# A change to a kernel

A Trainium2 kernel in raw Bass. Each change is traced through the code before it is run; then its result is given, and at the end why.

## The inputs

From the reference program:

~~~python
D_MODEL = 1024
BATCH = 1
SEQ = 512
DEPTH = 2
D_RNN = 1024
RNN_BLOCKS = 16
RNN_BLOCK = D_RNN // RNN_BLOCKS
CONV_WIDTH = 4
LRU_C = 8.0
N_HEADS = 16
QK_NOPE = 64
QK_ROPE = 32
V_HEAD = 64
Q_LORA = 384
KV_LORA = 256
ROPE_THETA = 10000.0
Q_BLOCK = 128
D_MIX = N_HEADS * V_HEAD
IN_WIDTH = 2 * D_RNN + Q_LORA + KV_LORA + QK_ROPE + 2 * D_MIX
D_FF = 3 * D_MODEL
FFN_CONV_WIDTH = 3
ALPHA = (2 * DEPTH) ** 0.25
BETA = (8 * DEPTH) ** -0.25
EPS = 1e-6
NEG_INF = -1e30
N_MIXERS = 4
GROUP_WIDTH = D_MODEL // N_MIXERS
HEAD_DIM = 64
N_GROUP_HEADS = GROUP_WIDTH // HEAD_DIM
D_FF_2 = 4 * D_MODEL
N_MOD = 6
RMS_EPS = 1e-6
NEG_INF_2 = -1e30
ROPE_THETA_2 = 500000.0
ROPE_DIM = HEAD_DIM // 4
CONV_WIDTH_2 = 3
CMP_BLOCK = 32
CMP_STRIDE = 16
CMP_HIDDEN = 2 * HEAD_DIM
SLC_BLOCK = 64
N_SLC = 16
N_INIT_BLOCKS = 1
N_LOCAL_BLOCKS = 2
FORCE_BONUS = 1e4
WINDOW = 512
N_BRANCH = 3
GLA_DK = HEAD_DIM // 2
GLA_DV = HEAD_DIM
GLA_RANK = 16
GLA_TAU = 16.0
GLA_CHUNK = 64
GMLP_CHUNK = 128
def setup_inputs(seed=0):
    out = dict(first_inputs(seed))
    for name, value in second_inputs(seed + 1).items():
        if name != "x":
            out[name + "_2"] = value
    return out
def setup_inputs(seed=0):
    import zlib
    import numpy as np
    out = dict(_drawn_inputs(seed))
    spreads = {}
    factors = {'conv_b': 2.677,
     'gx_b': 8.0,
     'ga_b': 30.78,
     'q_norm_g': 8.0,
     'kv_norm_g': 8.0,
     'ffn_conv_b': 5.001,
     'cmp_pos_2': 2.969}
    for name, (base, spread) in spreads.items():
        noise = np.random.default_rng([zlib.crc32(name.encode()), seed]).standard_normal(out[name].shape)
        drawn = base * np.exp(spread * noise) if base else spread * noise
        out[name] = __import__('jax').numpy.asarray(drawn.astype(out[name].dtype))
    for name, factor in factors.items():
        out[name] = (out[name] * factor).astype(out[name].dtype)
    return out
~~~

## The kernel

This version passes the check below. Parts that the changes do not touch are left out, as marked.

~~~python
from contextlib import ExitStack, contextmanager
import numpy as np
import concourse.bass as bass
from concourse import mybir
F32 = mybir.dt.float32
F32R = mybir.dt.float32r
BF16 = mybir.dt.bfloat16
I32 = mybir.dt.int32
ALU = mybir.AluOpType
ACT = mybir.ActivationFunctionType
AX = mybir.AxisListType
P = 128
S = 512
D = 1024
DEPTH = 2
TT = S // P
KD = D // P
# ... lines 18 to 25 left out
KF = D_FF // P
# ... lines 27 to 35 left out
GW = D // 4
HD = 64
GH = 4
KF2 = 4 * D // P
N_MOD = 6
CONV2 = 3
CMP, STRIDE = 32, 16
# ... lines 43 to 97 left out
        self.eng, self.own, self.count = eng, own, {}
    def go(self, ins, sem=None, n=1):
        sem = sem if sem is not None else self.own
        ins.then_inc(sem, n)
        key = id(sem)
        self.count[key] = self.count.get(key, 0) + n
        return self.count[key]
    def __call__(self, ins, sem=None, n=1):
        sem = sem if sem is not None else self.own
# ... lines 107 to 110 left out
    def sem(name):
        h = nc.alloc_semaphore(f"{name}_{nc.next_id()}")
        made.append(h)
        return h
    with ExitStack() as mem:
        def sb(name, shape, dt=F32):
            return mem.enter_context(nc.sbuf_tensor(f"{name}_{nc.next_id()}", shape, dt))
# ... lines 118 to 123 left out
class RingMemory:
    def __init__(self, sb, width=KD * P):
        self.raw = sb("raw", [P, WeightRing.RAW, width])
# ... lines 127 to 132 stand in the diff
    RAW, SPLIT = 3, 3
    def __init__(self, sem, memory):
        self.memory, self.start, self.ready = memory, memory.start, memory.ready
        self.arrived = [sem(f"raw_arrived{i}") for i in range(self.RAW)]
        self.hi_ready, self.lo_ready, self.used = sem("w_hi_ready"), sem("w_lo_ready"), sem("w_used")
    def raw(self, i):
        return self.memory.raw[:, (self.start + i) % self.RAW, :]
    def hi(self, i):
        return self.memory.hi[:, (self.start + i) % self.SPLIT, :]
# ... lines 142 to 145 left out
    def load(self, sp, i, pieces):
        if i < self.ready:
            return
        if i - self.RAW >= self.ready:
            sp.wait_ge(self.lo_ready, i - self.RAW - self.ready + 1)
        for view, src in pieces:
            sp.dma_start(view(self.raw(i)), src).then_inc(self.arrived[i % self.RAW], 16)
    def split_hi(self, act, i, width, n=1, order=None, arrived=None):
        if i < self.ready:
            return
        act.wait_ge(self.arrived[i % self.RAW], arrived or 16 * n * self.loads(i))
        if i >= self.SPLIT:
            act.wait_ge(self.used, i - self.SPLIT + 1)
        pairs = order(self.raw(i), self.hi(i)) if order else [(self.raw(i)[:, 0:width], self.hi(i)[:, 0:width])]
        for a, b in pairs:
            last = act.activation(b, a, ACT.Copy)
        last.then_inc(self.hi_ready, 1)
    def split_lo(self, eng, i, width, order=None):
        if i < self.ready:
            return
        eng.wait_ge(self.hi_ready, i - self.ready + 1)
        if order is None:
            eng.tensor_tensor(self.lo(i)[:, 0:width], self.raw(i)[:, 0:width], self.hi(i)[:, 0:width].bitcast(F32),
                              ALU.subtract).then_inc(self.lo_ready, 1)
            return
        for (a, b), (_, c) in zip(order(self.raw(i), self.hi(i)), order(self.raw(i), self.lo(i))):
            last = eng.tensor_tensor(c, a, b.bitcast(F32), ALU.subtract)
        last.then_inc(self.lo_ready, 1)
# ... lines 174 to 182 left out
def conv(dve, do, out, src, taps, bias, last_sem=None):
# ... lines 184 to 186 left out
    else:
        do(dve.tensor_scalar(out, src, taps[-1], bias, ALU.mult, ALU.add))
    for back in range(1, n):
# ... lines 190 to 196 stand in the diff
        dims = "n" if len(v.shape) == 3 else ""
        layers = [v[layer].rearrange(f"{dims} (k p) -> ({dims} k) p", p=P) for layer in range(v.shape[0])]
        rows = sum(src.shape[0] for src in layers)
# ... lines 200 to 203 left out
        for src in layers:
            sources.append((src, len(groups) - 1, at, src.shape[0]))
# ... lines 206 to 211 stand in the diff
        pos_i = sb("pos_i", [P, 2, S], I32)
        ang = sb("ang", [P, 4, S])
        tmp = sb("tmp", [P, S])
# ... lines 215 to 217 left out
        with nc.Block() as block:
            @block.sync
            def _(sp):
                sp.dma_start(m.table[:, :], table).then_inc(small_in, 16)
                sp.dma_start(pos_i[:, 0, :], positions[0, :].partition_broadcast(P)).then_inc(small_in, 16)
                sp.dma_start(pos_i[:, 1, :], positions_2[0, :].partition_broadcast(P)).then_inc(small_in, 16)
                for t in range(TT):
                    sp.dma_start(m.x[:, t, :], x[0, t * P:(t + 1) * P, :]).then_inc(x_in, 16)
# ... lines 226 to 236 stand in the diff
                pe.wait_ge(x_in, 16 * TT)
                for t in range(TT):
                    turn_tile(pe, m, m.x[:, t, :], t).then_inc(turned, 1)
# ... lines 240 to 244 left out
            def _(act):
                for t in range(TT):
                    act.wait_ge(turned, t + 1)
                    for half in range(2):
                        act.activation(features(m.xt_hi, t, half), banks(t, half), ACT.Copy).then_inc(hi_ready, 1)
                act.wait_ge(angles, 1)
                do = Steps(act, act_done)
# ... lines 252 to 257 stand in the diff
            def _(dve):
# ... lines 259 to 290 left out
def turn_tile(pe, m, src, t):
    for k in range(KD):
        last = pe.transpose(m.ps[:, 2 * t + k // 4, (k % 4) * P:(k % 4 + 1) * P], src[:, k * P:(k + 1) * P], m.ident)
    return last
# ... lines 295 to 317 stand in the diff
    def __init__(self, m, l, sem, sb, memory, weight, kt, act_in, following, act_scale=1.0):
        self.act_scale, self.act_in_ready = act_scale, None
        self.m, self.l, self.weight, self.kt, self.act_in, self.following = m, l, weight, kt, act_in, following
        self.ring = WeightRing(sem, memory)
# ... lines 322 to 331 left out
        for i, src in enumerate(self.following):
            self.ring.load(sp, self.kt + i, [src])
    def scalar(self, act):
        for k in range(self.chunks):
            self.ring.split_hi(act, k, D)
            if self.act_in is not None and k < self.kt:
                if k >= WeightRing.SPLIT:
                    act.wait_ge(self.ring.used, k - WeightRing.SPLIT + 1)
                if self.act_in_ready is not None:
                    act.wait_ge(self.act_in_ready, k // 2 + 1)
                act.activation(self.a_hi[:, k % WeightRing.SPLIT, :], self.act_in[:, k, :], ACT.Copy,
                               scale=self.act_scale)\
                    .then_inc(self.a_hi_ready, 1)
# ... lines 345 to 354 stand in the diff
                dve.tensor_tensor(self.a_lo[:, n, :], self.act_in[:, k, :], self.a_hi[:, n, :].bitcast(F32),
                                  ALU.subtract).then_inc(self.a_lo_ready, 1)
            else:
                dve.scalar_tensor_tensor(out=self.a_lo[:, n, :], in0=self.act_in[:, k, :], scalar=self.act_scale,
                                         in1=self.a_hi[:, n, :].bitcast(F32), op0=ALU.mult,
                                         op1=ALU.subtract).then_inc(self.a_lo_ready, 1)
    def tensor(self, pe):
        m, kt = self.m, self.kt
# ... lines 363 to 384 left out
def product_and_layer_norm(nc, m, l, memory, weight, kt, gain, bias, act_in=None, following=(), act_scale=1.0):
    with stage(nc) as (sem, sb):
        product = TokenProduct(m, l, sem, sb, memory, weight, kt, act_in, following, act_scale)
        own_dve, own_act, stats, root_ready, rows_in, inverted, scaled, normed, turned, hi_ready = (
            sem(n) for n in ("own_dve", "own_act", "stats", "root_ready", "rows_in", "inverted", "scaled", "normed",
                             "turned", "hi_ready"))
# ... lines 391 to 393 left out
        r = sb("root", [P, TT])
        features = lambda v, t, half: v[:, 4 * half:4 * half + 4, t * P:(t + 1) * P]
        banks = lambda t, half: m.ps[:, 2 * t + half, :].rearrange("p (k c) -> p k c", k=4)
        with nc.Block() as block:
# ... lines 398 to 416 left out
            def _(act):
                product.scalar(act)
                do = Steps(act, own_act)
                def hi(t):
                    act.wait_ge(turned, t + 1)
                    for half in range(2):
                        do.go(act.activation(features(m.xt_hi, t, half), banks(t, half), ACT.Copy), hi_ready)
                for t in range(TT):
# ... lines 425 to 428 left out
                    if t:
                        hi(t - 1)
# ... lines 431 to 437 stand in the diff
                        dve.wait_ge(hi_ready, 2 * t + half + 1)
                        do.go(dve.tensor_tensor(features(m.xt_lo, t, half), banks(t, half),
# ... lines 440 to 457 left out
class GroupNorms:
    def __init__(self, m, l, sem, sb, merged):
        self.m, self.l, self.merged = m, l, merged
# ... lines 461 to 473 stand in the diff
                act.wait_ge(self.summed, k - 1)
            do.go(act.activation(self.sq[:, k % 2, :], self.merged[:, k, :], ACT.Square), self.squared)
# ... lines 476 to 478 left out
    def tensor(self, pe):
        for k in range(KD):
            pe.wait_ge(self.squared, k + 1)
# ... lines 482 to 498 stand in the diff
        product = TokenProduct(m, l, sem, sb, memory, weight, kt, act_in, following)
        own_dve, own_act, root_ready, added, root_2_ready, normed, turned = (
            sem(n) for n in ("own_dve", "own_act", "root_ready", "added", "root_2_ready", "normed", "turned"))
        if groups:
            group_norms = GroupNorms(m, l, sem, sb, act_in)
            product.act_in_ready = group_norms.normed
        sums = sb("square_sums", [P, 2, TT])
        tmp = sb("scaled", [P, 2, D])
# ... lines 507 to 513 stand in the diff
            def _(sp):
# ... lines 515 to 548 left out
            @block.vector
# ... lines 550 to 557 stand in the diff
                        dve.wait_ge(root_ready, t + 1)
# ... lines 559 to 569 left out
def modulated_turn(nc, m, l, memory, first_tiles, room):
    C = m.cols3[:, l, :]
# ... lines 572 to 580 stand in the diff
        affine = TurnedAffine(m, sem, m.in_gain[:, 0, :], m.mod[:, 0:KD], turned, room[0])
        with nc.Block() as block:
# ... lines 583 to 601 left out
            def _(pe):
# ... lines 603 to 614 stand in the diff
                do(dve.tensor_tensor(m.mod[:, :], m.mod_sum[:, l, :], C[:, BM:BM + N_MOD * KD], ALU.add))
# ... lines 616 to 621 left out
                for t in range(TT):
                    s = sums[:, t:t + 1]
                    dve.wait_ge(summed, t + 1)
# ... lines 625 to 640 stand in the diff
def tiles_ahead(w, l, columns=(0, P, 2 * P)):
    return [(tile_view, tile_weights(w, l, c)) for c in columns]
# ... lines 643 to 646 left out
def tile_product(pe, m, ring, i, out, cols=P):
    w_hi, w_lo = (tile_view(v) for v in ring.slot(i))
    for k in range(KD):
        last = matmul3(pe, out, (w_hi[:, k, 0:cols], w_lo[:, k, 0:cols]), (m.xt_hi[:, k, :], m.xt_lo[:, k, :]),
                       k == 0, k == KD - 1)
    return last
def in_projection(nc, m, l, memory, w_in, gx_w, ga_w, yr, tb, mult, lat, kpe):
    C = m.cols1[:, l, :]
# ... lines 655 to 660 left out
    tiles = [("x", j, j * P) for j in range(KR)] + [("lat", j, LAT0 + j * P) for j in range(KQ + KKV)] \
# ... lines 662 to 664 left out
    BANKS = 4
    emptied = []
    for i, (kind, _, _) in enumerate(tiles):
        emptied.append(sum((k in on_act) == (kind in on_act) for k, _, _ in tiles[:i + 1]))
    with stage(nc) as (sem, sb):
        ring = WeightRing(sem, memory)
# ... lines 671 to 676 left out
        squared, summed, rooted, lat_ready, lat_hi = (sem("lat_" + n) for n in ("squared", "summed", "rooted", "ready",
                                                                                "hi"))
# ... lines 679 to 683 left out
        sq, root = th[:, 0, 0:2, :], th[:, 1, 0:2, :]
# ... lines 685 to 862 left out
        ring = WeightRing(sem, RingMemory(sb, HG * QK * KQ))
        own_dve, own_act, out_ready, dve_emptied, act_emptied, spread, roped, v_ready, v_out = (
            sem(n) for n in ("own_dve", "own_act", "out_ready", "dve_emptied", "act_emptied", "spread", "roped",
                             "v_ready", "v_out"))
# ... lines 867 to 971 left out
def attention(nc, m, heads, scale, finish, loads=()):
    with stage(nc) as (sem, sb):
        loaded = sem("loaded")
        scored, peaked, exped, normed, turned, copied, valued, finished, own_dve = (
            sem(n) for n in ("scored", "peaked", "exped", "normed", "turned", "copied", "valued", "finished",
                             "own_dve"))
        SCORES, PROBS, TURNED = 4, 8, 3
        LAG_TURN, LAG_COPY, LAG_VALUES = 4, 5, 6
# ... lines 980 to 982 left out
        U = len(heads) * TT
        with nc.Block() as block:
# ... lines 985 to 991 left out
            def _(pe):
# ... lines 993 to 1019 left out
                for u in range(U + LAG_VALUES):
# ... lines 1021 to 1024 left out
                    if 0 <= u - LAG_VALUES < U:
                        values(u - LAG_VALUES)
# ... lines 1027 to 1033 stand in the diff
                        do(dve.tensor_reduce(st[:, 3, u % 8:u % 8 + 1], m.ps[:, u % SCORES, 0:n], AX.X, ALU.max))
# ... lines 1035 to 1037 left out
                    if 0 <= v < U:
                        n = (v % TT + 1) * P
                        dve.wait_ge(exped, v + 1)
# ... lines 1041 to 1047 stand in the diff
                        finish(dve, do, h, m.ps[:, 6 + h % 2, :], finished)
# ... lines 1049 to 1067 left out
def conv_up(nc, m, l, memory, w_up, w_mod, hid, following):
    tap = lambda n, j: m.cols2[:, l, 2 * KF * n + j:2 * KF * n + j + 1]
    with stage(nc) as (sem, sb):
        ring = WeightRing(sem, memory)
        memory.leave(2 * KF, len(following))
        own, conved, gelued, emptied, mod_used, mod_summed, mod_copied = (
            sem(n) for n in ("own", "conved", "gelued", "emptied", "mod_used", "mod_summed", "mod_copied"))
# ... lines 1075 to 1078 left out
        acc = sb("mod_acc", [P, N_MOD * D])
# ... lines 1080 to 1085 stand in the diff
            def _(sp):
# ... lines 1087 to 1103 left out
            def _(pe):
                for i in range(TILES):
                    ring.wait_split(pe, i)
# ... lines 1107 to 1116 stand in the diff
                do = Steps(dve, own)
# ... lines 1118 to 1154 left out
def relu_up(nc, m, l, memory, w_up, hid, following):
    with stage(nc) as (sem, sb):
        ring = WeightRing(sem, memory)
# ... lines 1158 to 1160 left out
        BANKS = 6
# ... lines 1162 to 1194 left out
FM_TILES = [[(0, i * P, P)] for i in range(9)] \
# ... lines 1196 to 1199 left out
TM = 2 * HD + 2 * GW
def in_projection_2(nc, m, l, memory, w_in, fm, tm, merged, qr, kz, vd, gates):
    C = m.cols3[:, l, :]
    TILES, A, BANKS = len(FM_TILES), 2 * HD + GW, 6
    FIRST_GATE = FM["small"] + 1
    rows = lambda i: FM_TILES[i][-1][0] + FM_TILES[i][-1][2]
    narrow = lambda v, i: tile_view(v)[:, :, 0:rows(i)] if i < TILES else v[:, 0:TM]
    order = lambda raw, out, i: [(narrow(raw, i), narrow(out, i))]
# ... lines 1208 to 1213 stand in the diff
        a = sb("a", [P, 2, S])
# ... lines 1215 to 1220 left out
        with nc.Block() as block:
# ... lines 1222 to 1235 left out
            def _(act):
# ... lines 1237 to 1248 left out
                for t in range(TT):
                    act.activation(tm[:, t, 0:A], m.ps[:, t, 0:A], ACT.Copy).then_inc(values_out, 1)
            @block.tensor
            def _(pe):
                for i in range(TILES):
                    ring.wait_split(pe, i)
# ... lines 1255 to 1264 stand in the diff
                                  start=True, stop=True).then_inc(spread, 1)
                for k in range(KD):
                    ring.wait_split(pe, TILES + k)
                    if k == 0:
                        pe.wait_ge(emptied, TILES)
# ... lines 1270 to 1278 left out
            def _(dve):
# ... lines 1280 to 1293 left out
                            do(dve.tensor_tensor(kz[half, n - 2, r, :], a[half, 0, :], a[half, 1, :], ALU.add))
# ... lines 1295 to 1300 stand in the diff
                        rotate(i - FM["q"], i)
# ... lines 1302 to 1332 left out
def pooled_linear_and_gmlp(nc, m, l, weights, fm, tm, gates, merged):
    C = m.cols3[:, l, :]
    GB = 6
    scale = HD ** -0.5
# ... lines 1337 to 1340 left out
    with stage(nc) as (sem, sb):
        own, own_act = sem("own"), sem("own_act")
# ... lines 1343 to 1360 left out
        hid = sb("cmp_hidden", [P, 2, 32])
# ... lines 1362 to 1389 left out
        with nc.Block() as block:
# ... lines 1391 to 1407 left out
            def _(pe):
                def gla_kv(n):
# ... lines 1410 to 1413 left out
                    pe.matmul(m.ps[:, GLA_KV + n % 2, 0:GW], klz[:, n % 2, n // 2, :],
                              tm[:, n // 2, 2 * HD:2 * HD + GW], start=True, stop=True).then_inc(gla_kv_done, 1)
                pe.matmul(m.ps[:, GLA_GATE, :], gw2[DK:DK + RANK, :], fm[DK:DK + RANK, FM["small"], :], start=True,
                          stop=True).then_inc(gla_gate_done, 1)
                pe.transpose(m.ps[:, CMP_POS, 0:CMP], pos[:, :], m.ident[0:CMP, 0:CMP]).then_inc(cmp_pos_turned, 1)
                for g in range(GH):
                    last = pe.transpose(m.ps[:, MLP_WS, g * P:(g + 1) * P], w[:, g, :], m.ident)
                last.then_inc(mlp_turned, 1)
                pe.wait_ge(cmp_z_ready, 1)
                for j in range(2):
                    rows = slice(j * HD, (j + 1) * HD)
                    for r1 in range(CMP):
                        last = pe.matmul(m.ps[:, CMP_HID + j, 0:N], w1[rows, r1, :], z[rows, :, r1],
                                         start=(r1 == 0), stop=(r1 == CMP - 1))
                last.then_inc(cmp_hid_done, 1)
                pe.wait_ge(gla_scaled, 1)
                for t in range(TT):
                    last = pe.transpose(m.ps[:, GLA_KL, t * P:(t + 1) * P], qk[:, 2, t * P:(t + 1) * P], m.ident)
# ... lines 1432 to 1503 left out
            def _(act):
# ... lines 1505 to 1513 left out
                do.go(act.activation(e[:, 0, :], b[:, 1, :], ACT.Exp), gla_exp_ready)
                do.go(act.activation(e[:, 3, :], b[:, 0, :], ACT.Exp), gla_exp_ready)
                act.wait_ge(mlp_summed, 1)
                do.go(act.activation(vst[:, 1, :], vst[:, 1, :], ACT.Sqrt, scale=1.0 / HD, bias=m.eps[:, 0:1]), mlp_rooted)
                act.wait_ge(cmp_hid_done, 1)
                do.go(act.activation(th[:, :, 0:N], m.ps[:, CMP_HID:CMP_HID + 2, 0:N],
                                     ACT.Tanh, scale=0.5), cmp_tanh)
                for j in range(2):
                    do.go(act.activation(la[:, 1 + j, :], fm[:, FM["lg"] + j, :], ACT.Tanh, scale=0.5), gla_silu)
# ... lines 1523 to 1537 left out
            def _(dve):
# ... lines 1539 to 1644 left out
                for j in range(2):
                    dve.wait_ge(gla_rooted, j + 1)
                    do(dve.reciprocal(r[:, j, :], r[:, j, :]))
                    do(dve.scalar_tensor_tensor(out=r[:, j, :], in0=r[:, j, :], scalar=0.5, in1=la[:, 1 + j, :],
# ... lines 1649 to 1654 stand in the diff
        yr, tb, mult = hid[:, 0:KR, :], hid[:, KR:KR + KD, :], hid[:, KR + KD:2 * KR + KD, :]
        with ExitStack() as mixer:
            sbm = lambda name, shape, dt=F32: mixer.enter_context(nc.sbuf_tensor(f"{name}_{nc.next_id()}", shape, dt))
            kpe = sbm("k_pe", [P, S])
            with ExitStack() as projection:
# ... lines 1660 to 1666 stand in the diff
            tmp = mult[:, 6, :]
            for first in (0, HALF):
                mla_heads(nc, m, l, first, HALF // HG, a["w_uq"], a["w_ukv"], kpe, q_all, k_all, v_all, mult)
                def finish(dve, do, h, out, sem):
                    half, tile = slice(64 * (h % 2), 64 * (h % 2) + 64), (first + h) // 2
                    do(dve.scalar_tensor_tensor(out=tmp[half, :], in0=tb[half, tile, :], scalar=1.0, in1=out[half, :],
                                                op0=ALU.add, op1=ALU.mult))
# ... lines 1674 to 1685 stand in the diff
        hid = sb("hidden", [P, KF2, S])
        FMN = len(FM_TILES)
        merged, fm, gates = hid[:, 0:KD, :], hid[:, KD:KD + FMN, :], hid[:, KD + FMN:KD + FMN + 6, :]
        with ExitStack() as mixers:
            sbm = lambda name, shape, dt=F32: mixers.enter_context(nc.sbuf_tensor(f"{name}_{nc.next_id()}", shape, dt))
            tm = sbm("token_major", [P, TT, TM])
            with ExitStack() as nsa:
                sbn = lambda name, shape, dt=F32: nsa.enter_context(nc.sbuf_tensor(f"{name}_{nc.next_id()}", shape, dt))
                small = lambda name, shape: mixers.enter_context(
                    nc.sbuf_tensor(f"{name}_{nc.next_id()}", shape, F32, side="right"))
# ... lines 1696 to 1716 left out
        memory = RingMemory(sb)
# ... lines 1718 to 1724 stand in the diff
def turned_activations(nc, m):
    with nc.sbuf_tensor(f"xt_hi_{nc.next_id()}", [P, KD, S], F32R, side="right") as hi, \
            nc.sbuf_tensor(f"xt_lo_{nc.next_id()}", [P, KD, S], F32R, side="right") as lo:
        m.xt_hi, m.xt_lo = hi, lo
# ... lines 1729 to 1731 left out
def program(nc, a, table, where, out):
    m = Memory()
    with ExitStack() as ctx:
        def sb(name, shape, dt=F32):
            return ctx.enter_context(nc.sbuf_tensor(name, shape, dt))
        m.ps = ctx.enter_context(nc.psum_tensor("ps", [P, 8, S], F32))
        m.x = sb("x_tokens", [P, TT, D])
        m.table = sb("table", [P, table.shape[1]])
        part = lambda name: m.table[:, where[name][0]:where[name][0] + where[name][1]]
        m.ident, m.causal, m.upper, m.chunk, m.halves, m.pick = (
            part(name) for name in ("ident", "causal", "upper", "chunk", "halves", "pick"))
        m.cmp_add, m.cmp_mul, m.freq1, m.freq2, m.state_mask = (
            part(name) for name in ("cmp_add", "cmp_mul", "freq1", "freq2", "state"))
        m.ones, m.eps = sb("ones", [P, P]), sb("eps", [P, 1])
# ... lines 1746 to 1749 left out
        first = ctx.enter_context(ExitStack())
# ... lines 1751 to 1754 left out
        vectors = [(m.cond_raw[:, :, :], a["c_2"])]
        for cols, names in ((m.cols1, ("conv_w", "conv_b", "gx_b", "ga_b", "lru_lambda", "q_norm_g", "kv_norm_g")),
# ... lines 1757 to 1759 left out
            for name in names:
                v = a[name]
                parts = [v[:, n] for n in range(v.shape[1])] if name == "ffn_conv_w" else [v]
                for part_ in parts:
                    n = int(np.prod(part_.shape[1:])) // P
# ... lines 1765 to 1771 stand in the diff
        m.mod, m.in_gain, m.out_gain, m.gain_rows = sb("mod", [P, N_MOD * KD]), sb("in_gain", [P, 2, KD]), \
            sb("out_gain", [P, 2, KD]), sb("gain_rows", [P, 2, D])
# ... lines 1774 to 1787 left out
    table, where = constants()
# ... lines 1789 to 1798 left out
~~~

## The check

Each version is built for the chip and then run in the instruction-level simulator with its race detector on. The run must end, and the outputs must be finite and agree with the reference within bounds. A version can fail by a data race, a semaphore race, a deadlock, NaN or inf, wrong values, a read of memory that it has not written, or a refusal by the build. The simulator fills memory that was never written with NaN and refuses most reads of bytes that still belong to an earlier tile.

## Change 1, to the kernel above

~~~diff
--- before.py
+++ after.py
@@ -127,6 +127,9 @@
         self.hi = sb("w_hi", [P, WeightRing.SPLIT, width], F32R)
         self.lo = sb("w_lo", [P, WeightRing.SPLIT, width], F32R)
         self.start, self.ready = 0, 0
+    def begin(self, start, ready):
+        self.start, self.ready = start, ready
+        return self
     def leave(self, chunks, ahead):
         self.start, self.ready = (self.start + chunks) % WeightRing.RAW, ahead
 class WeightRing:
@@ -190,7 +193,7 @@
         ins = dve.scalar_tensor_tensor(out=out[:, back:], in0=src[:, :S - back], scalar=taps[n - 1 - back],
                                        in1=out[:, back:], op0=ALU.mult, op1=ALU.add)
         do(ins, last_sem if back == n - 1 else None)
-def start_up(nc, m, x, positions, positions_2, table, vectors):
+def start_up(nc, m, x, positions, positions_2, table, vectors, memory, first_tiles):
     groups, at = [], P
     sources = []
     for out, v in vectors:
@@ -206,6 +209,7 @@
             at += src.shape[0]
     G = len(groups)
     with stage(nc) as (sem, sb):
+        ring = WeightRing(sem, memory)
         small_in, x_in, vectors_in, cleared, done, angles, act_done, turned, hi_ready, lo_done, columns_turned, \
             columns_out = (sem(n) for n in ("small_in", "x_in", "vectors_in", "cleared", "done", "angles", "act_done",
                                             "turned", "hi_ready", "lo_done", "columns_turned", "columns_out"))
@@ -226,11 +230,15 @@
                 sp.wait_ge(cleared, 1)
                 for src, g, at, rows in sources:
                     sp.dma_start(staged[at:at + rows, g, :], src).then_inc(vectors_in, 16)
+                for i, src in enumerate(first_tiles):
+                    ring.load(sp, i, [src])
             @block.gpsimd
             def _(pool):
                 pool.memset(staged[:, :, :], 0.0).then_inc(cleared, 1)
                 pool.memset(m.ones[:, :], 1.0).then_inc(cleared, 1)
                 pool.memset(m.eps[:, :], EPS).then_inc(cleared, 1)
+                for i in range(len(first_tiles)):
+                    ring.split_lo(pool, i, KD * P)
             @block.tensor
             def _(pe):
                 pe.wait_ge(small_in, 48)
@@ -252,6 +260,8 @@
                 for n, (sin, cos) in enumerate(((m.sin1, m.cos1), (m.sin2, m.cos2))):
                     do(act.activation(sin[:, :], ang[:, 2 * n, :], ACT.Sin))
                     do(act.activation(cos[:, :], ang[:, 2 * n + 1, :], ACT.Sin))
+                for i in range(len(first_tiles)):
+                    ring.split_hi(act, i, KD * P)
                 act.wait_ge(columns_out, G)
                 do(act.activation(m.cond[:, :], m.cond_raw[:, 0, :], ACT.Tanh, scale=0.5))
             @block.vector
@@ -295,23 +305,26 @@
 class TurnedAffine:
     def __init__(self, m, sem, gain, shift, turned, tmp):
         self.m, self.gain, self.shift, self.turned = m, gain, shift, turned
-        self.product_ready, self.hi_ready, self.lo_ready = sem("product_ready"), sem("hi_ready"), sem("lo_ready")
+        self.product_ready, self.hi_ready, self.lo_ready, self.odd_ready = (
+            sem(n) for n in ("product_ready", "hi_ready", "lo_ready", "odd_ready"))
         self.tmp = tmp
     def scalar(self, act):
-        def hi(k):
-            act.wait_ge(self.product_ready, k + 1)
-            act.activation(self.m.xt_hi[:, k, :], self.tmp[:, k, :], ACT.Copy).then_inc(self.hi_ready, 1)
         act.wait_ge(self.turned, TT)
         for k in range(KD):
             banks = self.m.ps[:, k // 4::2, (k % 4) * P:(k % 4 + 1) * P]
             act.activation(self.tmp[:, k, :].rearrange("p (t c) -> p t c", t=TT), banks, ACT.Identity,
                            scale=self.gain[:, k:k + 1], bias=self.shift[:, k:k + 1]).then_inc(self.product_ready, 1)
-            if k:
-                hi(k - 1)
-        hi(KD - 1)
+            if k % 2 == 0:
+                act.wait_ge(self.product_ready, k + 1)
+                act.activation(self.m.xt_hi[:, k, :], self.tmp[:, k, :], ACT.Copy).then_inc(self.hi_ready, 1)
     def vector(self, dve):
         for k in range(KD):
-            dve.wait_ge(self.hi_ready, k + 1)
+            if k % 2 == 0:
+                dve.wait_ge(self.hi_ready, k // 2 + 1)
+            else:
+                dve.wait_ge(self.product_ready, k + 1)
+                dve.tensor_copy(self.m.xt_hi[:, k, :], self.tmp[:, k, :]).then_inc(self.odd_ready, 1)
+                dve.wait_ge(self.odd_ready, k // 2 + 1)
             dve.tensor_tensor(self.m.xt_lo[:, k, :], self.tmp[:, k, :], self.m.xt_hi[:, k, :].bitcast(F32),
                               ALU.subtract).then_inc(self.lo_ready, 1)
 class TokenProduct:
@@ -345,10 +358,8 @@
     def gpsimd(self, pool):
         for k in range(self.chunks):
             self.ring.split_lo(pool, k, D)
-    def vector(self, dve):
-        if self.act_in is None:
-            return
-        for k in range(self.kt):
+    def vector(self, dve, tiles):
+        for k in tiles:
             n = k % WeightRing.SPLIT
             dve.wait_ge(self.a_hi_ready, k + 1)
             if self.act_scale == 1.0:
@@ -431,7 +442,7 @@
                 hi(TT - 1)
             @block.vector
             def _(dve):
-                product.vector(dve)
+                product.vector(dve, range(kt))
                 do = Steps(dve, own_dve)
                 def lo(t):
                     for half in range(2):
@@ -461,13 +472,11 @@
         self.squared, self.summed, self.rooted, self.normed = (
             sem(n) for n in ("group_squared", "group_summed", "group_rooted", "group_normed"))
         self.sq = sb("group_squares", [P, 2, S])
-        self.root = sb("group_root", [P, 2, S])
+        self.root = sb("group_root", [P, KD // 2, S])
     def scalar(self, act, do):
         def root(g):
-            if g >= 2:
-                act.wait_ge(self.normed, g - 1)
             act.wait_ge(self.summed, 2 * g + 2)
-            do.go(act.activation(self.root[:, g % 2, :], self.m.ps[:, g, :], ACT.Sqrt, scale=1.0 / GW,
+            do.go(act.activation(self.root[:, g, :], self.m.ps[:, g, :], ACT.Sqrt, scale=1.0 / GW,
                                  bias=self.m.eps[:, 0:1]), self.rooted)
         for k in range(KD):
             if k >= 2:
@@ -482,17 +491,16 @@
             pe.matmul(self.m.ps[:, k // 2, :], self.m.ones[:, :], self.sq[:, k % 2, :], start=(k % 2 == 0),
                       stop=(k % 2 == 1)).then_inc(self.summed, 1)
         pe.wait_ge(self.rooted, KD // 2)
-    def vector(self, dve, do):
+    def vector(self, dve, do, g):
         GG = 7
         C = self.m.cols3[:, self.l, :]
-        for g in range(KD // 2):
-            dve.wait_ge(self.rooted, g + 1)
-            r = self.root[:, g % 2, :]
-            do(dve.reciprocal(r, r))
-            for k in (2 * g, 2 * g + 1):
-                t = self.merged[:, k, :]
-                do(dve.scalar_tensor_tensor(out=t, in0=t, scalar=C[:, GG + k:GG + k + 1], in1=r, op0=ALU.mult,
-                                            op1=ALU.mult), self.normed if k % 2 else None)
+        dve.wait_ge(self.rooted, g + 1)
+        r = self.root[:, g, :]
+        do(dve.reciprocal(r, r))
+        for k in (2 * g, 2 * g + 1):
+            t = self.merged[:, k, :]
+            do(dve.scalar_tensor_tensor(out=t, in0=t, scalar=C[:, GG + k:GG + k + 1], in1=r, op0=ALU.mult,
+                                        op1=ALU.mult), self.normed if k % 2 else None)
 def product_and_rms_norm(nc, m, l, memory, weight, kt, gain_rows, act_in=None, following=(), turn_by=None,
                          groups=False):
     with stage(nc) as (sem, sb):
@@ -507,7 +515,7 @@
         if turn_by:
             gain, shift, room = turn_by
             xn = room[:, KD:2 * KD, :].rearrange("p (t k) s -> p t (k s)", t=TT)
-            squares = sb("squares", [P, 2, D])
+            squares = room[:, 2 * KD:2 * KD + 4, :].rearrange("p (t k) s -> p t (k s)", t=2)
             affine = TurnedAffine(m, sem, gain, shift, turned, room[:, 0:KD, :])
         with nc.Block() as block:
             @block.sync
@@ -550,8 +558,13 @@
             def _(dve):
                 do = Steps(dve, own_dve)
                 if groups:
-                    group_norms.vector(dve, do)
-                product.vector(dve)
+                    group_norms.vector(dve, do, 0)
+                    for g in range(KD // 2):
+                        if g + 1 < KD // 2:
+                            group_norms.vector(dve, do, g + 1)
+                        product.vector(dve, range(2 * g, 2 * g + 2))
+                else:
+                    product.vector(dve, range(kt))
                 for t in range(TT + 1):
                     if t < TT:
                         xt, s = m.x[:, t, :], sums[:, 0, t:t + 1]
@@ -572,9 +585,7 @@
     NG, BM = 15, 47
     with stage(nc) as (sem, sb):
         ring = WeightRing(sem, memory)
-        own, own_act, summed, normed, turned, diag_ready, spread = (
-            sem(n) for n in ("own", "own_act", "summed", "normed", "turned", "diag_ready", "spread"))
-        diag = sb("diag", [P, 2, P])
+        own, own_act, summed, normed, turned = (sem(n) for n in ("own", "own_act", "summed", "normed", "turned"))
         sums = sb("square_sums", [P, TT])
         xn = room[1][:, 0:KD, :].rearrange("p (t k) s -> p t (k s)", t=TT)
         squares = room[1][:, KD:KD + 4, :].rearrange("p (t k) s -> p t (k s)", t=2)
@@ -603,12 +614,6 @@
                 for t in range(TT):
                     pe.wait_ge(normed, t + 1)
                     turn_tile(pe, m, xn[:, t, :], t).then_inc(turned, 1)
-                pe.wait_ge(affine.product_ready, KD)
-                for i in range(2 * KD):
-                    pe.wait_ge(diag_ready, i + 1)
-                    b, c = divmod(i, 4)
-                    pe.matmul(m.ps[:, b, c * P:(c + 1) * P], m.ones[:, :], diag[:, i % 2, :],
-                              start=True, stop=True).then_inc(spread, 1)
             @block.vector
             def _(dve):
                 do = Steps(dve, own)
@@ -625,16 +630,6 @@
                     do(dve.reciprocal(s, s))
                     do(dve.tensor_scalar(xn[:, t, :], m.x[:, t, :], s, None, ALU.mult), normed)
                 affine.vector(dve)
-                for i in range(2 * KD):
-                    n, k = divmod(i, KD)
-                    if i >= 2:
-                        dve.wait_ge(spread, i - 1)
-                    do(dve.tensor_scalar(diag[:, i % 2, :], m.ident, m.out_gain[:, n, k:k + 1], None, ALU.mult),
-                       diag_ready)
-                dve.wait_ge(spread, 2 * KD)
-                for n in range(2):
-                    do(dve.tensor_copy(m.gain_rows[:, n, :],
-                                       m.ps[:, 2 * n:2 * n + 2, :].rearrange("p b c -> p (b c)")))
     memory.leave(0, len(first_tiles))
 def tile_weights(w, l, c0, n=P):
     return w[l, :, c0:c0 + n].rearrange("(k p) c -> p k c", p=P)
@@ -1027,7 +1022,7 @@
             @block.vector
             def _(dve):
                 do = Steps(dve, own_dve)
-                for u in range(U + LAG_VALUES + 2):
+                for u in range(U + LAG_VALUES + 3):
                     if u < U:
                         n = (u % TT + 1) * P
                         dve.wait_ge(scored, u + 1)
@@ -1041,7 +1036,7 @@
                         do(dve.reciprocal(st[:, 2, v % 8:v % 8 + 1], st[:, 1, v % 8:v % 8 + 1]))
                         do.go(dve.tensor_scalar(p[:, v % PROBS, 0:n], p[:, v % PROBS, 0:n], st[:, 2, v % 8:v % 8 + 1],
                                                 None, ALU.mult), normed)
-                    w = u - LAG_VALUES - 1
+                    w = u - LAG_VALUES - 2
                     if w >= 0 and w % TT == TT - 1:
                         h = w // TT
                         dve.wait_ge(valued, (h + 1) * TT)
@@ -1080,6 +1075,7 @@
         BANKS, TILES = 6, 2 * KF
         PARTS = N_MOD * D // MOD_COLS
         CHUNKS = KD * PARTS
+        MOD_SUMS = 4
         LAG = 4
         with nc.Block() as block:
             @block.sync
@@ -1107,10 +1103,13 @@
                     if i >= BANKS:
                         pe.wait_ge(emptied, i - BANKS + 1)
                     tile_product(pe, m, ring, i, m.ps[:, i % BANKS, :]).then_inc(ring.used, 1)
-                pe.wait_ge(mod_used, CHUNKS)
-                for j in range(N_MOD * KD):
-                    last = pe.matmul(m.ps[:, 6, j:j + 1], acc[:, j * P:(j + 1) * P], m.ones[:, 0:1], start=True,
-                                     stop=True)
+                    first = (i - TILES) * MOD_SUMS + N_MOD * KD
+                    if first == 0:
+                        pe.wait_ge(mod_used, CHUNKS)
+                    if first >= 0:
+                        for j in range(first, first + MOD_SUMS):
+                            last = pe.matmul(m.ps[:, 6, j:j + 1], acc[:, j * P:(j + 1) * P], m.ones[:, 0:1],
+                                             start=True, stop=True)
                 last.then_inc(mod_summed, 1)
             @block.vector
             def _(dve):
@@ -1208,6 +1207,10 @@
     with stage(nc) as (sem, sb):
         ring = WeightRing(sem, memory)
         memory.leave(TILES + KD, 0)
+        diag_ready, gain_spread, gain_out = sem("diag_ready"), sem("gain_spread"), sem("gain_out")
+        diag = sb("diag", [P, 4, P])
+        GAIN_TILES = {0: (0, 0), 1: (0, 4), 6: (1, 0), 7: (1, 4)}
+        GAIN_COPIES = {3: 0, 9: 1}
         emptied, own, own_act, zeroed, tanh, sig_ready, spread, copied, values_out = (
             sem(n) for n in ("emptied", "own", "own_act", "zeroed", "tanh", "sig_ready", "spread", "copied",
                              "values_out"))
@@ -1255,10 +1258,20 @@
                     if i >= BANKS:
                         pe.wait_ge(emptied, i - BANKS + 1)
                     tile_product(pe, m, ring, i, m.ps[0:rows(i), i % BANKS, :], rows(i)).then_inc(ring.used, 1)
+                    if i - 1 in GAIN_TILES:
+                        n, k0 = GAIN_TILES[i - 1]
+                        pe.wait_ge(diag_ready, n * KD + k0 + 4)
+                        if n and k0 == 0:
+                            pe.wait_ge(gain_out, 1)
+                        for k in range(k0, k0 + 4):
+                            last = pe.matmul(m.ps[:, 6 + k // 4, (k % 4) * P:(k % 4 + 1) * P], m.ones[:, :],
+                                             diag[:, k % 4, :], start=True, stop=True)
+                        last.then_inc(gain_spread, 1)
                     g = i - FIRST_GATE
                     if 0 <= g < 6:
                         if g == 0:
                             pe.wait_ge(sig_ready, 1)
+                            pe.wait_ge(gain_out, 2)
                         if g >= 2:
                             pe.wait_ge(copied, g - 1)
                         pe.matmul(m.ps[:, 6 + g % 2, :], m.pick[0:3 * GH, g * P:(g + 1) * P], sig[0:3 * GH, :],
@@ -1295,6 +1308,18 @@
                 for i in range(TILES):
                     dve.wait_ge(ring.used, i + 1)
                     do(dve.tensor_copy(fm[0:rows(i), i, :], m.ps[0:rows(i), i % BANKS, :]), emptied)
+                    if i in GAIN_TILES:
+                        n, k0 = GAIN_TILES[i]
+                        if n or k0:
+                            dve.wait_ge(gain_spread, 2 * n + k0 // 4)
+                        for k in range(k0, k0 + 4):
+                            do.go(dve.tensor_scalar(diag[:, k % 4, :], m.ident, m.out_gain[:, n, k:k + 1], None,
+                                                    ALU.mult), diag_ready)
+                    if i in GAIN_COPIES:
+                        n = GAIN_COPIES[i]
+                        dve.wait_ge(gain_spread, 2 * n + 2)
+                        do.go(dve.tensor_copy(m.gain_rows[:, n, :], m.ps[:, 6:8, :].rearrange("p b c -> p (b c)")),
+                              gain_out)
                     if i in (FM["ac"], FM["ac"] + 1):
                         short_conv(i - FM["ac"])
                     if i in (FM["q"], FM["q"] + 1):
@@ -1649,6 +1674,8 @@
                                                 op0=ALU.mult, op1=ALU.mult))
                     do(dve.tensor_tensor(merged[:, 4 + j, :], m.ps[:, GLA_O + j, :], r[:, j, :], ALU.mult))
 def first_block_layer(nc, m, l, a):
+    right = lambda scope: lambda name, shape, dt=F32: scope.enter_context(
+        nc.sbuf_tensor(f"{name}_{nc.next_id()}", shape, dt, side="right"))
     with ExitStack() as mem:
         sb = lambda name, shape: mem.enter_context(nc.sbuf_tensor(f"{name}_{nc.next_id()}", shape, F32))
         hid = sb("hidden", [P, KF, S])
@@ -1660,7 +1687,8 @@
                 sbp = lambda name, shape, dt=F32: projection.enter_context(
                     nc.sbuf_tensor(f"{name}_{nc.next_id()}", shape, dt))
                 lat = sbp("latents", [P, KQ + KKV, S])
-                in_projection(nc, m, l, RingMemory(sbp), a["w_in"], a["gx_w"], a["ga_w"], yr, tb, mult, lat, kpe)
+                memory = RingMemory(right(projection)).begin(0, 3)
+                in_projection(nc, m, l, memory, a["w_in"], a["gx_w"], a["ga_w"], yr, tb, mult, lat, kpe)
             HALF = HEADS // 2
             q_all, k_all = sbm("q_all", [QK, HALF, S]), sbm("k_all", [QK, HALF, S])
             v_all = sbm("v_all", [P, TT, HALF * V_HEAD])
@@ -1674,12 +1702,13 @@
                     do(dve.tensor_tensor(yr[half, tile, :], yr[half, tile, :], tmp[half, :], ALU.add), sem)
                 values = lambda h: lambda b: v_all[:, b, (h // 2) * P:(h // 2 + 1) * P]
                 attention(nc, m, [(q_all[:, h, :], k_all[:, h, :], values(h)) for h in range(HALF)], MLA_SCALE, finish)
-        memory = RingMemory(lambda name, shape, dt=F32: mem.enter_context(
-            nc.sbuf_tensor(f"{name}_{nc.next_id()}", shape, dt)))
+        end = KD + 2 * KF + KF
+        memory = RingMemory(right(mem)).begin(-end % WeightRing.RAW, 0)
         product_and_layer_norm(nc, m, l, memory, a["w_out"], KD, a["ln1_g"], a["ln1_b"], act_in=yr, act_scale=0.5,
                                following=tiles_ahead(a["w_up"], l, (0, D_FF, P)))
         conv_up(nc, m, l, memory, a["w_up"], a["w_mod_2"], hid, rows_ahead(a["w_down"], l))
-        product_and_layer_norm(nc, m, l, memory, a["w_down"], KF, a["ln2_g"], a["ln2_b"], act_in=hid)
+        product_and_layer_norm(nc, m, l, memory, a["w_down"], KF, a["ln2_g"], a["ln2_b"], act_in=hid,
+                               following=tiles_ahead(a["w_in"], (l + 1) % DEPTH))
 def second_block_layer(nc, m, l, a):
     with ExitStack() as mem:
         sb = lambda name, shape, dt=F32: mem.enter_context(nc.sbuf_tensor(f"{name}_{nc.next_id()}", shape, dt))
@@ -1718,7 +1747,7 @@
         with turned_activations(nc, m):
             product_and_rms_norm(nc, m, l, memory, a["w_o_2"], KD, m.gain_rows[:, 0, :], act_in=merged, groups=True,
                                  following=tiles_ahead(a["w_up_2"], l),
-                                 turn_by=(m.in_gain[:, 1, :], m.mod[:, 3 * KD:4 * KD], hid[:, KD:3 * KD, :]))
+                                 turn_by=(m.in_gain[:, 1, :], m.mod[:, 3 * KD:4 * KD], hid[:, KD:3 * KD + 4, :]))
             relu_up(nc, m, l, memory, a["w_up_2"], hid, rows_ahead(a["w_down_2"], l))
         product_and_rms_norm(nc, m, l, memory, a["w_down_2"], KF2, m.gain_rows[:, 1, :], act_in=hid)
 @contextmanager
@@ -1765,7 +1794,11 @@
                     vectors.append((cols[:, :, at:at + n], part_))
                     at += n
         with turned_activations(nc, m):
-            start_up(nc, m, a["x"], a["positions"], a["positions_2"], table, vectors)
+            with ExitStack() as ahead:
+                memory = RingMemory(lambda name, shape, dt=F32: ahead.enter_context(
+                    nc.sbuf_tensor(name, shape, dt, side="right")))
+                start_up(nc, m, a["x"], a["positions"], a["positions_2"], table, vectors, memory,
+                         tiles_ahead(a["w_in"], 0))
             with nc.Fori(0, DEPTH) as l:
                 first_block_layer(nc, m, l, a)
         first.close()
~~~

### Trace

1. Hunks in order.
- `RingMemory.begin` sets start and ready.
- `start_up` gains a ring, three loads, three splits.
- `TurnedAffine` moves odd k of `xt_hi` to the vector engine, with semaphore `odd_ready`.
- `TokenProduct.vector` takes a range.
- `GroupNorms.root` grows from 2 to 4 slots and loses its `normed` wait; its vector part becomes one group per call.
- `squares` moves into `room`.
- The group norms and a_lo work interleave.
- `modulated_turn` loses `diag` and `gain_rows`; `in_projection_2` gains them in banks 6 and 7.
- Attention's finish moves one unit later.
- `conv_up` spreads its 48 mod sums over tiles.
- The rings of `first_block_layer` go to the right side and carry tiles across stages and loop trips.
- `room` becomes `hid[:, KD:3 * KD + 4, :]`.

2. Ring in `start_up`. start=0, ready=0, so tiles 0, 1, 2 land in slots 0, 1, 2. `load`: i-3 is negative, no wait. `split_hi` waits on `arrived`, `split_lo` on `hi_ready` 1, 2, 3. SP waits only for `cleared`, which the pool raises before its splits. The scalar engine's splits stand before `columns_out`, and no printed producer of `columns_out` needs them. No cycle appears.

3. Do the same bytes reach `in_projection`? The `ahead` ring is allocated on the right side after `xt_hi`/`xt_lo` and closes before `Fori`. The projection ring allocates raw, w_hi, w_lo on the same side, order and width, hence the same addresses; the other printed tensors of this block use the default side. The names differ, but the bytes were written by address. The first three x tiles are columns 0, P, 2P, matching `tiles_ahead`.

4. Ring phase over a trip. end=8+48+24=80, and -80 % 3 = 1. The w_out product runs from start 1 and leaves (1+8)%3=0 with 3 ready. `conv_up` leaves (0+48)%3=0. The w_down product covers 24 and its followers i=24, 25, 26 sit in slots 0, 1, 2. The next trip begins (0, 3). The phase agrees with step 2. The last trip loads w_in[0] unused, harmless.

5. Can `in_projection` overwrite an unread slot with ready=3? Load i=3: 0>=3 is false, so raw slot 0 is refilled; that raw was already split in the prior stage. Load i=6 waits `lo_ready` 1, which is tile 3's split of slot 0. `split_hi` 3 waits `used` 1, so w_hi slot 0 is read first. The left-out lines hold the remaining ring calls; the printed helpers handle ready tiles.

6. Are the ring bytes disturbed between trips? At trip start, hid, kpe and lat are on the left. The projection ring closes before heads and attention, which need no carried tile. The later ring starts with ready 0, so it assumes nothing.

7. `TurnedAffine`. k=0: scalar writes tmp, `product_ready`=1, then xt_hi 0, `hi_ready`=1; vector waits 1. k=1: vector waits `product_ready` 2, copies, `odd_ready`=1, waits 1, subtracts. k=6: `hi_ready` 4. k=7: `product_ready` 8, `odd_ready` 4. The same-engine read after write has its semaphore wait, which the Trainium skill requires on VectorE despite the DRAIN. Both operands are SBUF.

8. Group roots. Slots g=0..3 are written once each by the scalar engine, so the dropped wait guarded only reuse. Vector order: norm 0, norm 1, a_lo 0-1, norm 2, a_lo 2-3, norm 3, a_lo 4-5, a_lo 6-7. Scalar a_hi k waits `normed` k//2+1: for k=2 that is 2, already issued before a_lo 2. a_hi 3 waits `used` 1, which needs a_lo 0, earlier on vector. k=7 needs `normed` 4 and `used` 5 (a_lo 4), both earlier. PE waits `rooted` 4 before the product, and roots need only sums. No cycle. act_in[k] as read by a_lo is ordered through `normed` to `a_hi_ready`.

9. `squares`. room spans hid 8..27; tmp 0:8, xn 8:16, squares 16:20 are disjoint, and 4*512=2048=2*1024. hid has 32 chunks; merged 0..7 is untouched.

10. Gain rows. Vector i=0: `diag_ready` 4. PE i=1: waits 4, bank 6, `gain_spread` 1. Vector i=1: waits 1, then `diag_ready` 8. PE i=2: bank 7, spread 2. Vector i=3: waits 2, copies banks 6-7, `gain_out` 1. Vector i=6: waits 2, ready 12. PE i=7: waits 12 and `gain_out` 1, spread 3. Vector i=7: waits 3, ready 16. PE i=8: spread 4. Vector i=9: waits 4, `gain_out` 2. PE posts `used` i+1 before each wait, so vector i=1 and i=7 can progress.

11. Could the g=0 wait on `gain_out` 2 deadlock? It needs tile 9's `used`. The first nine tiles are plain; if "small" is index 8 or later, FIRST_GATE is at least 9, and `used` 10 is out by then. The list's tail is left out, but nine plain full tiles precede the packed ones. Banks 6 and 7 are then free for gates. Tile products use banks 0-5, so no collision. `out_gain` comes from the stage before and `gain_rows` is read only after this one.

12. Attention. range(U+9): last finish w=U-1 at u=U+7; w=U at the end fails w%4==3. Head h finishes at u=4h+11, after PE's values at u=4h+9; PE reuses that bank for head h+2 at u=4h+14. Ordered, no cycle.

13. `conv_up`. TILES=48: first=0 at i=36, then 4 per tile, last 44..47 at i=47: 48 columns, all in bank 6, outside banks 0-5. Each sum is a closed single matmul, read after `mod_summed`. Does `mod_used` reach CHUNKS before PE passes i=36? If a vector or pool loop paces chunks by tile, a late chunk would hang. MOD_COLS and that loop are left out. With LAG 4, 32 chunks would end by tile 35. Nothing printed shows otherwise.

14. Space: diag adds 2 KiB in `in_projection_2`. In the groups stage root adds 4 KiB and squares frees 8. The start-up ring is 36 KiB beside small tensors. `(l + 1) % DEPTH` is an index expression on the loop value; nothing printed refuses it.

15. No failure follows from a printed line. The riskiest new access is the read of w_hi/w_lo by `in_projection` as tiles already split, closed by equal right-side addresses and the phase sum -80 % 3 = 1. The remaining doubts are the chunk pacing at i=36 and the loop-index remainder. The forecast is a pass.

Verdict before the run: it passes the check (chance of passing: 75 in 100).

### Result

The version read memory that it had not written, or went out of bounds.

~~~text
RuntimeError: Attempt to read data for sbuf tensor w_hi_411 (id: 35) accessed memory that's potentially conflicting with
  - w_hi (line 1798, 
~~~

## Trying a fix

The message, cut after "(line 1798", refuses a read through w_hi_411 (id 35) of bytes that belong to w_hi. Only the RingMemory in `program` has bare names, so `start_up` wrote w_hi; w_hi_411 is likely the projection ring, which `begin(0, 3)` declares split, so tiles 0 to 2 are read unwritten by it. Step 3 saw the differing names and wrongly accepted equal addresses. The same slip waits at the loop's end: the `right(mem)` ring splits the `w_in` tiles that the next trip's projection ring reads. One set of tensors must write and read all carried tiles. Keeping 36 KiB allocated beside `q_all`, `k_all` and `v_all` (40 KiB) likely overfills SBUF. So the start-up tensors serve every stage, and the two scoped rings only reserve their bytes.

~~~diff
--- before.py
+++ after.py
@@ -1688,5 +1688,6 @@
                     nc.sbuf_tensor(f"{name}_{nc.next_id()}", shape, dt))
                 lat = sbp("latents", [P, KQ + KKV, S])
-                memory = RingMemory(right(projection)).begin(0, 3)
+                RingMemory(right(projection))
+                memory = m.carried.begin(0, 3)
                 in_projection(nc, m, l, memory, a["w_in"], a["gx_w"], a["ga_w"], yr, tb, mult, lat, kpe)
             HALF = HEADS // 2
@@ -1704,5 +1705,6 @@
                 attention(nc, m, [(q_all[:, h, :], k_all[:, h, :], values(h)) for h in range(HALF)], MLA_SCALE, finish)
         end = KD + 2 * KF + KF
-        memory = RingMemory(right(mem)).begin(-end % WeightRing.RAW, 0)
+        RingMemory(right(mem))
+        memory = m.carried.begin(-end % WeightRing.RAW, 0)
         product_and_layer_norm(nc, m, l, memory, a["w_out"], KD, a["ln1_g"], a["ln1_b"], act_in=yr, act_scale=0.5,
                                following=tiles_ahead(a["w_up"], l, (0, D_FF, P)))
@@ -1798,4 +1800,5 @@
                 memory = RingMemory(lambda name, shape, dt=F32: ahead.enter_context(
                     nc.sbuf_tensor(name, shape, dt, side="right")))
+                m.carried = memory
                 start_up(nc, m, a["x"], a["positions"], a["positions_2"], table, vectors, memory,
                          tiles_ahead(a["w_in"], 0))
~~~

Carried tiles are now written and read through the same w_hi and w_lo, at start-up and across trips, with starts 0 and 1 and ready counts unchanged. The scoped rings still reserve the same 36 KiB, so no space total grows. The main risk is that the start-up tensors are used after the `ahead` scope closes, which the build might refuse; the reservations must also match their addresses. A hidden fault in the chunk pacing of `conv_up` remains possible. A pass is more likely than not. Chance of passing: 66 in 100.

The patched version passed the check.

The run confirms the single-owner reading: every hand-over in the first block, including the back edge, passes with `m.carried`. No line of change 1's schedule is given up, but by the printed allocation order the accesses fall on the same bytes as before, so the patch mainly quiets the check (the patched version was not run on a chip). "serve every stage" is false: `mla_heads` and the second block build their own rings. The space estimate rests partly on left-out lines.

## Why change 1 failed

The deciding rule is in the page's own check text: the simulator "refuses most reads of bytes that still belong to an earlier tile". Ownership goes with the tensor that wrote, not with the address. Before change 1 the ring of `in_projection` started with ready 0, so each tile was written through the tensor that read it.

On a chip the printed allocation order gives equal addresses and the tile data would stand there, so likely only the checker objects; not run.

The trace in hindsight. Step 3 assumed that the simulator tracks addresses alone. Older hand-overs, such as w_out to `conv_up`, pass one `memory` object, so the writing and reading handles are the same; that protected them. Steps 4 and 6 argued phase and undisturbed bytes, which do not settle ownership; step 6 missed the same change of handle at each trip. Step 15 ranked this access riskiest, yet closed it with the address argument. Its "No failure follows from a printed line" is false: the check's text is printed, and so are the two allocations of `RingMemory`.

Step 13's "32 chunks would end by tile 35" rests on no printed `MOD_COLS`. The patched version keeps that hunk and passes, so the feared hang did not occur. It also keeps `(l + 1) % DEPTH`, the other doubt of step 15.

To carry over. When data is left in SBUF for a later stage that allocates its own tensor over the same bytes, check that every read of that data goes through the tensor that wrote it; for most reads equal addresses and ring phase do not satisfy this simulator.
